# A change to a kernel

A Trainium2 kernel in raw Bass for eight cores. Each change is traced through the code before it is run; then its result is given, and at the end why.

## The inputs

From the reference program:

~~~python
D_MODEL = 1024
BATCH = 16
SEQ = 256
DEPTH = 2
DEC_BATCH = 4
DEC_SEQ = 1024
GRID_W = 64
GROUP_W = D_MODEL // 4
CONV_W = 31
CHUNK = 128
GMLP_HEADS = 4
GMLP_HD = GROUP_W // GMLP_HEADS
POOL_WINDOWS = (2, 4, 8, 16)
POOL_GROUPS = len(POOL_WINDOWS)
POOL_GW = GROUP_W // POOL_GROUPS
RET_HEADS = 4
RET_HD = GROUP_W // RET_HEADS
RET_CHUNK = 128
ROPE_BASE = 10000.0
D_FF = -(-8 * D_MODEL // (3 * 256)) * 256
IN_COLS = 11 * GROUP_W
EPS = 1e-6
F32 = jnp.float32
def setup_inputs(seed: int = 0) -> dict:
    key = jax.random.key(seed)
    ks = jax.random.split(key, 32)
    nrm = lambda k, shape, s: jax.random.normal(k, shape, F32) * s
    gam = 1.0 - 2.0 ** jnp.linspace(-5.0, -12.0, RET_HEADS, dtype=F32)
    logit = jnp.log(gam) - jnp.log1p(-gam)
    return {
        'x_prompt': nrm(ks[0], (BATCH, SEQ, D_MODEL), 1.0),
        'x_sample': nrm(ks[1], (DEC_BATCH, DEC_SEQ, D_MODEL), 1.0),
        'state_ret': nrm(ks[2], (DEC_BATCH, DEPTH, 2, RET_HEADS, RET_HD, RET_HD), 0.25),
        'c': nrm(ks[3], (DEC_BATCH, D_MODEL), 1.0),
        'c_ctx': nrm(ks[4], (D_MODEL,), 1.0),
        'w_ada': nrm(ks[5], (DEPTH, D_MODEL, 6 * D_MODEL), 0.5 * D_MODEL ** -0.5),
        'b_ada': nrm(ks[6], (DEPTH, 6 * D_MODEL), 0.02),
        'g_norm1': 1.0 + nrm(ks[7], (DEPTH, D_MODEL), 0.02),
        'g_norm2': 1.0 + nrm(ks[8], (DEPTH, D_MODEL), 0.02),
        'w_in': nrm(ks[9], (DEPTH, D_MODEL, IN_COLS), D_MODEL ** -0.5),
        'w_out': nrm(ks[10], (DEPTH, D_MODEL, D_MODEL), D_MODEL ** -0.5),
        'conv_dw': nrm(ks[11], (DEPTH, CONV_W, GROUP_W), CONV_W ** -0.5),
        'conv_b': nrm(ks[12], (DEPTH, GROUP_W), 0.02),
        'conv_ln_g': 1.0 + nrm(ks[13], (DEPTH, GROUP_W), 0.02),
        'conv_ln_b': nrm(ks[14], (DEPTH, GROUP_W), 0.02),
        'conv_pw': nrm(ks[15], (DEPTH, GROUP_W, GROUP_W), GROUP_W ** -0.5),
        'gmlp_ws': nrm(ks[16], (DEPTH, GMLP_HEADS, CHUNK, CHUNK), CHUNK ** -0.5),
        'gmlp_b': 1.0 + nrm(ks[17], (DEPTH, GMLP_HEADS, CHUNK), 0.02),
        'pool_w': nrm(ks[18], (DEPTH, POOL_GROUPS, POOL_GW, POOL_GW), POOL_GW ** -0.5),
        'pool_scale': 1.0 + nrm(ks[19], (DEPTH, GROUP_W), 0.02),
        'ret_decay': logit[None, None, :] + nrm(ks[20], (DEPTH, 2, RET_HEADS), 0.05),
        'w_ffn_in': nrm(ks[21], (DEPTH, D_MODEL, 2 * D_FF), D_MODEL ** -0.5),
        'w_ffn_out': nrm(ks[22], (DEPTH, D_FF, D_MODEL), D_FF ** -0.5),
        'g_final': 1.0 + nrm(ks[23], (D_MODEL,), 0.02),
    }
~~~

## The kernel

This version passes the check below. Parts that the changes do not touch are left out, as marked.

~~~python
import contextlib
import math
import numpy as np
import concourse.bass as bass
import concourse.mybir as mybir
from concourse.bass_utils import run_bass_kernel_spmd
F32 = mybir.dt.float32
BF16 = mybir.dt.bfloat16
ALU = mybir.AluOpType
AF = mybir.ActivationFunctionType
DEPTH = 2
DFF = 2816
EPS = 1e-6
FFN_ORDER = ([(j, half) for half in range(2) for j in range(4)] + [(j, half) for j in range(4, 22) for half in range(2)])
FIRST_MODS = (2, 3, 0, 1)
MODS = [(l, cc) for l in range(DEPTH) for cc in FIRST_MODS + tuple(range(4, 12))]
# ... lines 17 to 19 left out
NSLOT = 4
SLOTW = 4096
ACT_WORDS = 12416
ARENA_WORDS = 17792
POOL_W = (2, 4, 8, 16)
class Sig:
    def __init__(self, prog, name, step=1):
        self.sem = prog.stack.enter_context(prog.nc.semaphore(name))
        self.value = prog.counts.setdefault(name, {})
        self.final = prog.final
        self.step = step
        self.n = 0
    def mark(self, *key):
        self.n += self.step
        if self.final:
            assert self.value[key] == self.n, (key, self.n)
        else:
            assert key not in self.value, key
            self.value[key] = self.n
        return self.sem
    def at(self, *key):
        return self.value[key] if self.final else self.value.get(key, 1)
# ... lines 42 to 44 left out
class Arena:
# ... lines 46 to 53 left out
    def alloc(self, dtype, shape):
# ... lines 55 to 66 left out
        elif len(shape) == 4:
            ap = ap.rearrange("p (a b c) -> p a b c", a=shape[1], b=shape[2])
        elif len(shape) == 5:
# ... lines 70 to 111 left out
    return off, cur
SPBF_OFF, NB = _spbf_layout()
class Ring:
    def __init__(self, prog, name, tiles):
        self.tiles = tiles
        self.order = prog.counts.setdefault(name + "_order", {})
        self.final = prog.final
        self.n = 0
        self.full = Sig(prog, name + "_full")
        self.by_act = Sig(prog, name + "_by_act")
        self.by_dve = Sig(prog, name + "_by_dve")
    def take(self, e, *key):
        if not self.final:
            self.order[key] = self.n
            self.order[self.n] = key
        assert self.order[key] == self.n
        before = self.order.get(self.n - len(self.tiles))
        self.n += 1
        if before is not None:
            reader = self.by_dve if before in self.by_dve.value else self.by_act
            e.wait_ge(reader.sem, reader.at(*before))
        return self.of(*key)
    def of(self, *key):
        return self.tiles[self.order.get(key, 0) % len(self.tiles)]
# ... lines 136 to 142 stand in the diff
                 (('ada', l, 8), 3), (('ada', l, 9), 0), (('gu', l), 3), (('wo', l, 0), 0), (('wo', l, 1), 1),
                 (('ffi', l, 0), 2), (('ada', l, 10), 3), (('ffi', l, 1), 3), (('ffi', l, 2), 0), (('ada', l, 11), 1), (('ffi', l, 3), 1)]
        for jj in range(4, 11):
            if l == 0 and jj < 8:
                names.append((('ada', 1, FIRST_MODS[jj - 4]), (jj + 2) % 4))
            names.append((('ffi', l, jj), (jj + 2) % 4))
        names += [(('ffo', l, i // 8, i % 8), (1 + i) % 4) for i in range(16)]
        order += [(name, (slot + l) % 4) for name, slot in names]
    return order
def _chunk_row(name):
    kind, l = name[0], name[1]
    per_layer = {k: n // 2 for k, n, _ in CHUNK_KINDS}[kind]
    return l * per_layer + (name[-1] if len(name) > 2 else 0)
def _chunk_view(name, s):
    kind = name[0]
    if kind in ('rk', 'rq', 'gu'):
        return s.rearrange("p (kt t c) -> p kt t c", kt=8, t=4)
    if kind == 'pool':
        return s[:, 0:2048].rearrange("p (kt c) -> p kt c", kt=8)
    if kind == 'dg':
        return s[:, 0:3968].rearrange("p (k c) -> p k c", k=31)
    if kind == 'ffi':
        return s.rearrange("p (kt two c) -> p kt two c", kt=8, two=2)
    if kind == 'ffo':
        return s[:, 0:2816].rearrange("p (j c) -> p j c", j=22)
    return s.rearrange("p (kt c) -> p kt c", kt=8)
def _emit(counts, final):
    nc = bass.Bass("TRN2", target_bir_lowering=False)
    dram_in = lambda n, s: nc.dram_tensor(n, s, F32, kind="ExternalInput").ap()
# ... lines 172 to 176 left out
    d_w = {kind: dram_in("w_" + kind, [n, 128, words]) for kind, n, words in CHUNK_KINDS}
    words_of = {kind: words for kind, _, words in CHUNK_KINDS}
    d_y = nc.dram_tensor("yT", [1024, 1024], F32, kind="ExternalOutput").ap()
    d_st = nc.dram_tensor("st", [2, 128, 1024], F32, kind="ExternalOutput").ap()
    with contextlib.ExitStack() as st:
        prog = Prog(nc, st, counts, final)
        T = lambda name, shape, dt: st.enter_context(nc.sbuf_tensor(name, shape, dt))
        xT = T("xT_sb", [128, 8, 1024], F32)
        hT = T("hT", [128, 8, 1024], BF16)
        yT = T("yTm", [128, 8, 1024], BF16)
        wring = T("wring", [128, NSLOT, SLOTW], BF16)
        arena_t = T("arena", [128, ARENA_WORDS], F32)
# ... lines 189 to 198 left out
        mod_l = [T("mod%d" % i, [128, 48], F32) for i in range(2)]
# ... lines 200 to 208 left out
        ps = [st.enter_context(nc.psum_tensor("ps%d" % i, [128, 512], F32)) for i in range(8)]
        blk = st.enter_context(nc.Block())
        HS = [slice(0, 512), slice(512, 1024)]
# ... lines 212 to 227 left out
        A = Arena(arena_t, ARENA_WORDS)
# ... lines 229 to 250 left out
        acc = A.alloc(F32, [128, 2, 1024])
        A.reset()
        act = A.alloc(BF16, [128, 22, 1024])
        sgt = A.alloc(F32, [128, 2, 512])
        assert A.off <= ACT_WORDS, A.off
        A.reset()
        s_gmlp = A.alloc(F32, [128, 2, 1024])
        sg = A.alloc(BF16, [128, 2, 1024])
        raw_w = raw.rearrange("p a b c -> p (a b c)")
        sigt = raw_w.bitcast(F32).rearrange("p (a b) -> p a b", a=2)
        am = raw_w.rearrange("p (a b) -> p a b", a=2)
        kept = yT[:, 0:2, :].rearrange("p a b -> p (a b)").bitcast(F32).rearrange("p (a b) -> p a b", a=4)
        dpb = yT[:, 4:6, :]
        qd = [yT[:, t, :] for t in (2, 3, 6, 7)]
        o_sb = ntmp.rearrange("p (t h) c -> p t h c", t=2)
        ob = sqb[:, 0:4, :].rearrange("p (t h) c -> p t h c", t=2)
        rso = rs_n
        big = Ring(prog, "big", ps[0:3])
        duo = Ring(prog, "duo", ps[3:5])
        turn = Ring(prog, "turn", ps[5:7])
        solo = Ring(prog, "solo", ps[7:8])
        sp_in = Sig(prog, "sp_in", 16)
        tab_in = Sig(prog, "tab_in", 16)
        sb_in = Sig(prog, "sb_in", 16)
        rope_in = Sig(prog, "rope_in", 16)
# ... lines 276 to 284 stand in the diff
        dec_act = Sig(prog, "dec_act")
        sq_done = Sig(prog, "sq_done")
        ln_done = Sig(prog, "ln_done")
        rs_done = Sig(prog, "rs_done")
        h_done = Sig(prog, "h_done")
        o_sq = Sig(prog, "o_sq")
        rso_done = Sig(prog, "rso_done")
        s_bf = Sig(prog, "s_bf")
        c_bf = Sig(prog, "c_bf")
# ... lines 294 to 299 stand in the diff
        mask_done = Sig(prog, "mask_done")
        sq_pair = Sig(prog, "sq_pair")
        n_done = Sig(prog, "n_done")
        modA_done = Sig(prog, "modA_done")
        mod_done = Sig(prog, "mod_done")
        hbd_zero = Sig(prog, "hbd_zero")
        qd_done = Sig(prog, "qd_done")
        s_scaled = Sig(prog, "s_scaled")
        s_step = Sig(prog, "s_step")
        o_norm = Sig(prog, "o_norm")
        y_ret = Sig(prog, "y_ret")
        pad_zero = Sig(prog, "pad_zero")
        h_edge = Sig(prog, "h_edge")
        c_norm = Sig(prog, "c_norm")
        pool_d = Sig(prog, "pool_d")
        x_final = Sig(prog, "x_final")
        pool_step = Sig(prog, "pool_step")
# ... lines 317 to 322 stand in the diff
            i = chunk_no[name]
            return slot_in[slot_of[i]].sem, slot_in[slot_of[i]].at(i)
        def state_before(i):
            if i == 0:
                return Sbuf[:, 0, :]
            return Sbuf[:, 1 + i // 2 % 2, :] if i % 2 else kept[:, i // 2 - 1, :]
# ... lines 329 to 336 stand in the diff
            for kt in range(8):
                for g in range(4):
                    ins = e.matmul(prow[g * 32:(g + 1) * 32, 0:128].rearrange("p (q j) -> p q j", q=4), lhsT=silu_c[:, kt, :],
                                   rhs=wv[:, kt, :, g, :], start=(kt == 0), stop=(kt == 7), tile_position=(0, g * 32), skip_group_check=True)
            ins.then_inc(duo.full.mark('mod', l, cc), 1)
        def pe_stats(e, l, w, half):
            pst = solo.take(e, 'stats', l, w, half)
            for kt in range(0, 8, 2):
                e.wait_ge(sq_pair.sem, sq_pair.at(l, w, half, kt))
                ins = e.matmul(pst[:], lhsT=ones_bf[:], rhs=sqb[:, kt, :], start=(kt == 0), stop=(kt == 6))
            ins.then_inc(solo.full.mark('stats', l, w, half), 1)
        def pe_project(e, wv_kt, l, w, half, *key, fine=False):
            pst = big.take(e, *key)
            if not fine:
                e.wait_ge(h_done.sem, h_done.at(l, w, half, 7))
            for kt in range(8):
                if fine:
                    e.wait_ge(h_done.sem, h_done.at(l, w, half, kt))
                ins = e.matmul(pst[:], lhsT=wv_kt(kt), rhs=hT[:, kt, HS[half]], start=(kt == 0), stop=(kt == 7))
            ins.then_inc(big.full.mark(*key), 1)
        def pe_rope(e, l, u):
            s, h, half = UNITS[u]
            e.wait_ge(big.by_dve.sem, big.by_dve.at('qk', l, s, h, half))
            ps2 = duo.take(e, 'rope', l, u)
            e.matmul(ps2[:], lhsT=ident, rhs=raw[:, 0, u % 2, :], start=True, stop=False)
            e.matmul(ps2[:], lhsT=Pm, rhs=raw[:, 1, u % 2, :], start=False, stop=True).then_inc(duo.full.mark('rope', l, u), 1)
        def pe_heads(e, l):
            for u, (s, h, half) in enumerate(UNITS):
                name = ('rk', l) if s == 0 else ('rq', l)
                if half == 0 and h == 0:
                    e.wait_ge(*w_here(name))
                wv = wview(name)
                pe_project(e, lambda kt: wv[:, kt, h, :], l, 0, half, 'qk', l, s, h, half, fine=(s == 0 and h == 0))
# ... lines 370 to 375 left out
                if u in (10, 13):
                    pe_mod(e, l, 4 + (u - 10) // 3)
            pe_rope(e, l, 15)
        def pe_pool_proj(e, l):
            wv = wview(('pool', l))
            e.wait_ge(*w_here(('pool', l)))
            for ti in range(2):
                for half in range(2):
                    pe_project(e, lambda kt: wv[:, kt, ti * 128:(ti + 1) * 128], l, 0, half, 'p', l, ti, half)
        def pe_key_transpose(e, l):
            e.wait_ge(duo.by_act.sem, duo.by_act.at('rope', l, 15))
            for h in range(4):
# ... lines 388 to 390 left out
                for c in range(8):
                    cs = slice(c * 128, (c + 1) * 128)
                    ins = e.transpose(out=pT[:, cs], in_=QK[:, 0, h, cs], identity=ident)
                ins.then_inc(turn.full.mark('tp', l, h), 1)
        def pe_values(e, l):
            wv = wview(('vv', l))
            e.wait_ge(*w_here(('vv', l)))
            for c in range(8):
                pst = big.take(e, 'vv', l, c)
                for kt in range(8):
                    ins = e.matmul(pst[:], lhsT=hT[:, kt, c * 128:(c + 1) * 128], rhs=wv[:, kt, :], start=(kt == 0), stop=(kt == 7))
# ... lines 402 to 415 left out
        def pe_conv_proj(e, l):
            cv = wview(('conv', l))
            e.wait_ge(*w_here(('conv', l)))
# ... lines 419 to 427 left out
        def pe_scores(e, l, c):
            cs = slice(c * 128, (c + 1) * 128)
            ps2 = [duo.take(e, 'att', l, c, d) for d in range(2)]
            for h in range(4):
                for d in range(2):
                    r = slice(d * 64, (d + 1) * 64)
                    ins = e.matmul(ps2[d][:, h * 128:(h + 1) * 128], lhsT=QK[r, 0, h, cs], rhs=QK[r, 1, h, cs], start=True, stop=True,
                                   tile_position=(d * 64, 0))
                    if h == 3:
                        ins.then_inc(duo.full.mark('att', l, c, d), 1)
        def pe_taps(e, l, c, part):
            ti, half = (c // 2) % 2, c // 4
            if c % 2 == 0 and part == 0:
                if c < 4:
                    e.wait_ge(*w_here(('dg', l, ti)))
# ... lines 443 to 445 left out
            dg = wview(('dg', l, ti))
            k0 = (c % 2) * 16 + part * 8
# ... lines 448 to 452 left out
        def pe_read_out(e, l, c):
            cs = slice(c * 128, (c + 1) * 128)
            oc = slice((c % 4) * 128, (c % 4 + 1) * 128)
# ... lines 456 to 458 left out
            e.wait_ge(duo.by_dve.sem, duo.by_dve.at('att', l, c, 1))
            for ti in range(2):
# ... lines 461 to 463 left out
                for part in range(3):
                    for hl in range(2):
                        h = 2 * ti + hl
                        v_h = vv[:, c, 256 + h * 64:256 + (h + 1) * 64]
                        lhsT, rhs = ((Sb[:, c, h, :], qd[h][:, cs]), (v_h, am[:, c % 2, h * 128:(h + 1) * 128]),
                                     (v_h, am[:, c % 2, 512 + h * 128:512 + (h + 1) * 128]))[part]
                        ins = e.matmul(psO[hl * 64:(hl + 1) * 64, oc], lhsT=lhsT, rhs=rhs, start=(part == 0), stop=(part == 2),
# ... lines 471 to 497 left out
        def pe_attention(e, l):
            pe_scores(e, l, 0)
            for c in range(8):
                pe_taps(e, l, c, 0)
                if c == 0:
                    pe_mod(e, l, 6)
                elif c == 4:
                    pe_c_mean(e, l, 0)
                elif c == 5:
                    pe_o_mean(e, l, 1, 0)
                elif c == 6:
# ... lines 509 to 512 left out
                if c == 2:
                    pe_mod(e, l, 7)
                elif c == 3:
                    pe_mod(e, l, 8)
                elif c == 4:
                    pe_o_mean(e, l, 0, 0)
                elif c == 5:
                    pe_c_var(e, l, 0)
                elif c == 6:
                    pe_o_var(e, l, 1, 0)
                    pe_mod(e, l, 9)
                pe_read_out(e, l, c)
        def pe_gate(e, l, ti, half):
            pst = duo.take(e, 'gate', l, ti, half)
# ... lines 527 to 531 left out
            ins.then_inc(duo.full.mark('gate', l, ti, half), 1)
# ... lines 533 to 537 left out
        def pe_gated(e, l):
            gu = wview(('gu', l))
            e.wait_ge(*w_here(('gu', l)))
# ... lines 541 to 565 left out
        def pe_out_proj(e, l):
            wv = [wview(('wo', l, hh)) for hh in range(2)]
            for half in range(2):
# ... lines 569 to 572 left out
                for ct in range(8):
                    if half == 0 and ct % 4 == 0:
                        e.wait_ge(*w_here(('wo', l, ct // 4)))
                    pst = big.take(e, 'wo', l, half, ct)
                    for kt in range(8):
                        ins = e.matmul(pst[:], lhsT=wv[ct // 4][:, kt, (ct % 4) * 128:(ct % 4 + 1) * 128], rhs=yT[:, kt, HS[half]],
# ... lines 579 to 582 left out
                    elif half == 0 and ct in (5, 6):
                        pe_pw(e, l, 1, ct - 5)
                    elif half == 1 and ct == 2:
                        pe_stats(e, l, 1, 0)
                    elif half == 1 and ct == 5:
                        pe_mod(e, l, 10)
        def pe_ffn(e, l):
            for n, (j, half) in enumerate(FFN_ORDER):
                wv = wview(('ffi', l, j // 2))
                cols = slice(j % 2 * 128, (j % 2 + 1) * 128)
                if j % 2 == 0 and half == 0:
                    e.wait_ge(*w_here(('ffi', l, j // 2)))
                pe_project(e, lambda kt: wv[:, kt, 0, cols], l, 1, half, 'G', l, j, half, fine=(j == 0))
                if n == 0:
                    pe_stats(e, l, 1, 1)
                pe_project(e, lambda kt: wv[:, kt, 1, cols], l, 1, half, 'Up', l, j, half, fine=(j == 0))
                if n == 6:
                    pe_mod(e, l, 11)
                elif l == 0 and n in (11, 15, 19, 23):
                    pe_mod(e, 1, FIRST_MODS[n // 4 - 2])
            for half in range(2):
                e.wait_ge(big.by_dve.sem, big.by_dve.at('Up', l, 21, half))
                for ct in range(8):
                    wv = wview(('ffo', l, half, ct))
                    e.wait_ge(*w_here(('ffo', l, half, ct)))
                    pst = big.take(e, 'ffo', l, half, ct)
                    for j in range(22):
                        ins = e.matmul(pst[:], lhsT=wv[:, j, :], rhs=act[:, j, HS[half]], start=(j == 0), stop=(j == 21))
                    ins.then_inc(big.full.mark('ffo', l, half, ct), 1)
                    if half == 1 and ct == 0:
                        pe_stats(e, l + 1, 0, 0)
# ... lines 614 to 622 stand in the diff
                pe_pool_proj(e, l)
                pe_key_transpose(e, l)
                pe_values(e, l)
                pe_conv_proj(e, l)
                pe_attention(e, l)
                pe_gated(e, l)
                pe_out_proj(e, l)
                pe_ffn(e, l)
            pe_stats(e, 2, 0, 1)
        def x_ready(e, l, w, half, kt):
            if l == 0 and w == 0:
                e.wait_ge(x_in[half][kt].sem, x_in[half][kt].at())
            elif w == 1:
                e.wait_ge(big.by_dve.sem, big.by_dve.at('wo', l, half, kt))
            else:
                e.wait_ge(big.by_dve.sem, big.by_dve.at('ffo', l - 1, half, kt))
        def act_sq(e, l, w, half, kt):
            x_ready(e, l, w, half, kt)
            if half:
                e.wait_ge(solo.full.sem, solo.full.at('stats', l, w, 0))
            e.activation(out=sqb[:, kt, :], in_=xT[:, kt, HS[half]], func=AF.Square).then_inc(sq_done.mark(l, w, half, kt), 1)
        def act_rs(e, l, w, half):
            e.wait_ge(solo.full.sem, solo.full.at('stats', l, w, half))
            e.activation(out=rs_n[:, half, :], in_=solo.of('stats', l, w, half)[:], func=AF.Ln, bias=EPS, scale=1.0).then_inc(
# ... lines 647 to 649 left out
        def act_shift(e, l, w, half, kt):
# ... lines 651 to 653 left out
            e.activation(out=hT[:, kt, HS[half]], in_=ntmp[:, kt % 4, :], func=AF.Identity,
# ... lines 655 to 669 left out
        def act_heads(e, l):
            for u, (s, h, half) in enumerate(UNITS):
# ... lines 672 to 676 left out
                e.wait_ge(duo.full.sem, duo.full.at('rope', l, u))
                e.activation(out=QK[:, s, h, HS[half]], in_=duo.of('rope', l, u)[:], func=AF.Copy).then_inc(
                    duo.by_act.mark('rope', l, u), 1)
# ... lines 680 to 682 left out
        def act_pool_values(e, l):
            if l == 0:
                e.wait_ge(pad_zero.sem, pad_zero.at('p'))
            for ti in range(2):
                for half in range(2):
                    e.wait_ge(big.full.sem, big.full.at('p', l, ti, half))
                    e.activation(out=pp[:, ti, 2 * half:2 * half + 2, 8:264],
                                 in_=big.of('p', l, ti, half)[:].rearrange("p (s x) -> p s x", s=2), func=AF.Copy).then_inc(
                        big.by_act.mark('p', l, ti, half), 1)
            for c in range(8):
                e.wait_ge(big.full.sem, big.full.at('vv', l, c))
                e.activation(out=vv[:, c, :], in_=big.of('vv', l, c)[:], func=AF.Copy).then_inc(big.by_act.mark('vv', l, c), 1)
        def act_state(e, l, i):
# ... lines 696 to 701 left out
            for d in range(2):
                r = slice(d * 64, (d + 1) * 64)
                c = 7 - i if d else i
                e.activation(out=Sb[r, c, :, :], in_=src[r, :].rearrange("p (h x) -> p h x", h=4), func=AF.Copy,
# ... lines 706 to 723 left out
        def act_c_bf(e, l, half):
# ... lines 725 to 727 left out
            e.activation(out=lnb[:], in_=acc[:, :, HS[half]], func=AF.Copy).then_inc(c_bf.mark(l, half), 1)
# ... lines 729 to 733 left out
        def act_o_out(e, l, ti, half):
            e.wait_ge(turn.full.sem, turn.full.at('o', l, ti, half))
            e.activation(out=o_sb[:, ti, half, :], in_=turn.of('o', l, ti, half)[:], func=AF.Copy)
            e.activation(out=ob[:, ti, half, :], in_=turn.of('o', l, ti, half)[:], func=AF.Copy).then_inc(
# ... lines 738 to 765 left out
        def act_pw(e, l, half, to):
            e.wait_ge(solo.full.sem, solo.full.at('pw', l, half, to))
            e.wait_ge(st_out.sem, st_out.at(l))
            e.activation(out=yT[:, to, HS[half]], in_=solo.of('pw', l, half, to)[:], func=AF.Copy).then_inc(
                solo.by_act.mark('pw', l, half, to), 1)
        def act_pm(e, l, ti, half):
            e.wait_ge(turn.full.sem, turn.full.at('pm', l, ti, half))
            e.activation(out=yT[:, 4 + ti, HS[half]], in_=turn.of('pm', l, ti, half)[:], func=AF.Identity,
# ... lines 774 to 807 left out
        def act_norm2_front(e, l):
            for kt in range(8):
                act_sq(e, l, 1, 0, kt)
            act_rs(e, l, 1, 0)
            for kt in range(8):
                act_shift(e, l, 1, 0, kt)
                act_sq(e, l, 1, 1, kt)
        def act_ffn(e, l):
            for n, (j, half) in enumerate(FFN_ORDER):
                if n == 0:
                    act_rs(e, l, 1, 1)
                e.wait_ge(big.full.sem, big.full.at('G', l, j, half))
                if n >= 2:
                    e.wait_ge(big.by_dve.sem, big.by_dve.at('Up', l, *FFN_ORDER[n - 2]))
                e.activation(out=sgt[:, n % 2, :], in_=big.of('G', l, j, half)[:], func=AF.Silu).then_inc(
                    big.by_act.mark('G', l, j, half), 1)
                if n < 4:
                    act_shift(e, l, 1, 1, 2 * n)
                    act_shift(e, l, 1, 1, 2 * n + 1)
            if l == 0:
                act_decay(e, 1)
            for kt in range(8):
                act_sq(e, l + 1, 0, 0, kt)
            act_rs(e, l + 1, 0, 0)
            for kt in range(8):
# ... lines 833 to 840 stand in the diff
            e.activation(out=lgcol[:], in_=SP('rdcol'), func=AF.Exp, scale=-1.0)
            e.activation(out=lgb[:], in_=SP('rdb'), func=AF.Exp, scale=-1.0).then_inc(lg_exp.mark(), 1)
            e.wait_ge(lg_exp.sem, lg_exp.at())
            e.activation(out=lgcol[:], in_=lgcol[:], func=AF.Ln, bias=1.0)
            e.activation(out=lgb[:], in_=lgb[:], func=AF.Ln, bias=1.0).then_inc(lg_ln.mark(), 1)
# ... lines 846 to 852 stand in the diff
                act_heads(e, l)
                act_pool_values(e, l)
                act_conv_gate(e, l)
                act_attention(e, l)
                act_norm2_front(e, l)
                act_ffn(e, l)
            act_rs(e, 2, 0, 1)
        def dve_mod_fin(e, l, cc):
            e.wait_ge(duo.full.sem, duo.full.at('mod', l, cc))
            i = MODS.index((l, cc))
            if i >= 2:
                e.wait_ge(mod_done.sem, mod_done.at(*MODS[i - 2]))
            e.transpose(out=mod_t[:, i % 2, :], in_=duo.of('mod', l, cc)[:, 0:128]).then_inc(duo.by_dve.mark('mod', l, cc), 1)
            e.wait_ge(duo.by_dve.sem, duo.by_dve.at('mod', l, cc))
            e.tensor_tensor(out=mod_l[l][:, cc * 4:cc * 4 + 4], in0=mod_t[:, i % 2, :].rearrange("p (q j) -> p q j", q=4)[:, :, 0],
                            in1=spc('b_fm', 48 * l + cc * 4, 4), op=ALU.add).then_inc(mod_done.mark(l, cc), 1)
            if cc in (3, 9):
                w = cc // 9
                e.wait_ge(mod_done.sem, mod_done.at(l, cc))
                e.scalar_tensor_tensor(out=modA_l[l][:, 8 * w:8 * w + 8], in0=mod_l[l][:, 8 + 24 * w:16 + 24 * w], scalar=1.0,
                                       in1=spc('g2' if w else 'g1', 8 * l, 8), op0=ALU.add, op1=ALU.mult).then_inc(
                    modA_done.mark(l, w), 1)
        def dve_pairs(e, l, w, half, *kts):
            for kt in kts:
# ... lines 877 to 892 left out
        def dve_decay(e, l):
            for d in range(2):
                for h in range(4):
                    hs = slice(h * 128, (h + 1) * 128)
# ... lines 897 to 901 left out
        def dve_heads(e, l):
            e.wait_ge(cs_in.sem, cs_in.at(l))
            for u, (s, h, half) in enumerate(UNITS):
# ... lines 905 to 914 left out
                if u in (10, 13):
                    dve_mod_fin(e, l, 4 + (u - 10) // 3)
# ... lines 917 to 945 left out
        def dve_pool_diff(e, l, ti):
            for gl, src in ((0, pA), (1, pB)):
                r = slice(gl * 64, (gl + 1) * 64)
# ... lines 949 to 995 left out
        def dve_ret_out(e, l, half):
            for ti in range(2):
                e.wait_ge(o_norm.sem, o_norm.at(l, ti, half))
                e.wait_ge(big.by_act.sem, big.by_act.at('sg', l, ti, half))
                e.tensor_tensor(out=yT[:, 6 + ti, HS[half]], in0=o_sb[:, ti, half, :], in1=sg[:, ti, HS[half]], op=ALU.mult).then_inc(
                    y_ret.mark(l, ti, half), 1)
        def dve_gate(e, l, ti, half):
            e.wait_ge(duo.full.sem, duo.full.at('gate', l, ti, half))
            e.tensor_tensor(out=s_gmlp[:, ti, HS[half]].rearrange("p (c i) -> p c i", c=4),
                            in0=duo.of('gate', l, ti, half)[:].rearrange("p (c i) -> p c i", c=4),
                            in1=spc('gb_tab', (l * 2 + ti) * 128, 128).unsqueeze(1).to_broadcast([128, 4, 128]),
                            op=ALU.add).then_inc(duo.by_dve.mark('gate', l, ti, half), 1)
        def dve_u(e, l, ti, half):
            e.wait_ge(big.full.sem, big.full.at('u', l, ti, half))
            e.wait_ge(duo.by_dve.sem, duo.by_dve.at('gate', l, ti, half))
            e.tensor_tensor(out=yT[:, 2 + ti, HS[half]], in0=big.of('u', l, ti, half)[:], in1=s_gmlp[:, ti, HS[half]], op=ALU.mult).then_inc(
                big.by_dve.mark('u', l, ti, half), 1)
        def dve_attention(e, l):
            e.wait_ge(mask_done.sem, mask_done.at(l, 'seg'))
            for c in range(8):
                for d in range(2):
                    e.wait_ge(duo.full.sem, duo.full.at('att', l, c, d))
                    e.tensor_tensor(out=am[:, c % 2, d * 512:(d + 1) * 512], in0=duo.of('att', l, c, d)[:], in1=dmaskT[:, d, :],
                                    op=ALU.mult).then_inc(duo.by_dve.mark('att', l, c, d), 1)
                if c == 0:
                    dve_mod_fin(e, l, 6)
                elif c == 1:
                    dve_pool_diff(e, l, 1)
                elif c == 3:
                    dve_mod_fin(e, l, 7)
                elif c == 4:
                    dve_mod_fin(e, l, 8)
                    dve_pool_diff(e, l, 0)
                elif c == 5:
                    dve_c_mean(e, l, 0)
                    dve_o_mean(e, l, 0, 0)
                elif c == 6:
                    dve_o_mean(e, l, 1, 0)
        def dve_gated(e, l):
            dve_c_norm(e, l, 0)
            dve_o_norm(e, l, 0)
            dve_mod_fin(e, l, 9)
# ... lines 1038 to 1049 left out
        def dve_out_proj(e, l):
            for ct in range(8):
# ... lines 1052 to 1054 left out
                elif ct == 3:
                    dve_o_norm(e, l, 1)
                elif ct == 4:
# ... lines 1058 to 1065 left out
            dve_mod_fin(e, l, 10)
# ... lines 1067 to 1071 left out
        def dve_ffn(e, l):
            for n, (j, half) in enumerate(FFN_ORDER):
                if n < 4:
                    dve_scale(e, l, 1, 1, 2 * n)
                    dve_scale(e, l, 1, 1, 2 * n + 1)
                e.wait_ge(big.full.sem, big.full.at('Up', l, j, half))
                e.wait_ge(big.by_act.sem, big.by_act.at('G', l, j, half))
                e.tensor_tensor(out=act[:, j, HS[half]], in0=big.of('Up', l, j, half)[:], in1=sgt[:, n % 2, :], op=ALU.mult).then_inc(
                    big.by_dve.mark('Up', l, j, half), 1)
                if n == 6:
                    dve_mod_fin(e, l, 11)
                elif l == 0 and n in (11, 15, 19, 23):
                    dve_mod_fin(e, 1, FIRST_MODS[n // 4 - 2])
            if l == 0:
                dve_decay(e, 1)
            for ct in range(8):
                dve_residual(e, l, 0, ct, 'ffo', 40)
                if ct % 2 and ct > 1:
                    dve_pairs(e, l + 1, 0, 0, ct - 3)
            dve_pairs(e, l + 1, 0, 0, 6)
            for ct in range(8):
                dve_residual(e, l, 1, ct, 'ffo', 40)
                if ct in (6, 7):
                    dve_pairs(e, l + 1, 0, 1, *((0, 2) if ct == 6 else (4, 6)))
                for kt in {1: (0, 1), 2: (2, 3), 3: (4, 5), 4: (6, 7)}.get(ct, ()):
                    if l == 0:
# ... lines 1098 to 1103 stand in the diff
            e.memset(ones_bf[:], 1.0 / 1024.0)
            e.memset(ones256[:], 1.0 / 256.0)
            e.memset(hbd[:], 0.0).then_inc(hbd_zero.mark(), 1)
            e.wait_ge(hbd_zero.sem, hbd_zero.at())
            e.memset(hbd[0:64, 0:64], 1.0 / 64.0)
            e.memset(hbd[64:128, 64:128], 1.0 / 64.0).then_inc(const_set.mark(), 1)
            e.memset(hcp[:], 0.0).then_inc(pad_zero.mark('h'), 1)
            e.memset(pp[:], 0.0).then_inc(pad_zero.mark('p'), 1)
            e.wait_ge(sp_in.sem, sp_in.at())
            e.wait_ge(lg_ln.sem, lg_ln.at())
            e.tensor_scalar(out=lgcol[:], in0=lgcol[:], scalar1=-1.0, scalar2=None, op0=ALU.mult)
# ... lines 1115 to 1124 stand in the diff
                dve_heads(e, l)
                dve_keys_queries(e, l)
                dve_conv_gate(e, l)
                dve_attention(e, l)
                dve_gated(e, l)
                dve_out_proj(e, l)
                dve_ffn(e, l)
            for kt in range(8):
                dve_final(e, 1, kt)
        def chunk_read(name):
            kind, l = name[0], name[1]
            if kind == 'ada':
                return duo.full.sem, duo.full.at('mod', l, name[2])
            last = {'rk': lambda: ('qk', l, 0, 3, 1), 'rq': lambda: ('qk', l, 1, 3, 1), 'pool': lambda: ('p', l, 1, 1),
                    'vv': lambda: ('vv', l, 7), 'conv': lambda: ('a1', l, 1, 1), 'dg': lambda: ('conv', l, name[2], 1),
                    'gu': lambda: ('u', l, 1, 1), 'wo': lambda: ('wo', l, 1, 4 * name[2] + 3),
                    'ffi': lambda: ('Up', l, 2 * name[2] + 1, 1), 'ffo': lambda: ('ffo', l) + name[2:]}[kind]()
            return big.full.sem, big.full.at(*last)
        def pool_load(e, i):
            name = chunks[i]
            n = words_of[name[0]]
# ... lines 1146 to 1151 stand in the diff
            e.wait_ge(big.by_act.sem, big.by_act.at('p', l, 1, 1))
            for ti in range(2):
                e.tensor_scalar(out=pp[:, ti, 1:4, 0:8], in0=pp[:, ti, 0:3, 256:264], scalar1=flag, scalar2=None,
                                op0=ALU.mult).then_inc(pool_step.mark(l, ti, 'e0'), 1)
                e.tensor_scalar(out=pp[:, ti, 0:3, 264:272], in0=pp[:, ti, 1:4, 8:16], scalar1=flag, scalar2=None,
                                op0=ALU.mult).then_inc(pool_step.mark(l, ti, 'e1'), 1)
        def pool_windows(e, l, ti):
            if ti:
                pool_edges(e, l)
            pv = pp[:, ti]
            if ti:
                e.wait_ge(pool_step.sem, pool_step.at(l, 1, 'e1'))
            else:
                e.wait_ge(pool_d.sem, pool_d.at(l, 1, 1))
            e.tensor_tensor(out=pA[:, :, 1:272], in0=pv[:, :, 1:272], in1=pv[:, :, 0:271], op=ALU.add).then_inc(
                pool_step.mark(l, ti, 2), 1)
            e.wait_ge(pool_step.sem, pool_step.at(l, ti, 2))
            e.tensor_tensor(out=pB[:, :, 2:271], in0=pA[:, :, 1:270], in1=pA[:, :, 3:272], op=ALU.add).then_inc(
                pool_step.mark(l, ti, 4), 1)
            e.wait_ge(pool_step.sem, pool_step.at(l, ti, 4))
            if ti:
                e.tensor_tensor(out=pA[:, :, 4:269], in0=pB[:, :, 2:267], in1=pB[:, :, 6:271], op=ALU.add).then_inc(
                    pool_step.mark(l, ti, 8), 1)
                e.wait_ge(pool_step.sem, pool_step.at(l, ti, 8))
                e.tensor_tensor(out=pB[:, :, 8:264], in0=pA[:, :, 4:260], in1=pA[:, :, 12:268], op=ALU.add).then_inc(
                    pool_step.mark(l, ti, 16), 1)
                e.wait_ge(pool_step.sem, pool_step.at(l, ti, 16))
            for gl, src in ((0, pA), (1, pB)):
                r = slice(gl * 64, (gl + 1) * 64)
                for side in range(2):
                    x = slice(8 + 248 * side, 16 + 248 * side)
                    ins = e.tensor_tensor(out=src[r, :, x], in0=src[r, :, x], in1=edge_tab[r, ti, :, side, :], op=ALU.mult)
                ins.then_inc(pool_step.mark(l, ti, 'edge', gl), 1)
        @blk.gpsimd
        def gpsimd(e):
# ... lines 1187 to 1198 stand in the diff
                if i in windows_after:
                    pool_windows(e, *windows_after[i])
        @blk.sync
        def sync(e):
            small_cols = SP32_OFF['gb_tab'][0]
            e.dma_start(out=sp[:, 0:small_cols], in_=d_sp[:, 0:small_cols]).then_inc(sp_in.mark(), 16)
            xTd = d_x.rearrange("(kt p) t -> p kt t", p=128)
# ... lines 1206 to 1212 stand in the diff
                e.dma_start(out=cs_t, in_=d_tabs.rearrange("p (a b) -> p a b", a=2)).then_inc(cs_in.mark(l), 16)
                if l == 0:
                    for kt in range(8):
# ... lines 1216 to 1221 stand in the diff
                e.dma_start(out=d_st[l].rearrange("p (a b) -> p a b", a=4), in_=kept).then_inc(st_out.mark(l), 16)
            yTd = d_y.rearrange("(kt p) t -> p kt t", p=128)
            for half in range(2):
                for kt in range(8):
                    e.wait_ge(x_final.sem, x_final.at(half, kt))
                    e.dma_start(out=yTd[:, kt, HS[half]], in_=xT[:, kt, HS[half]]).then_inc(y_out.mark(half, kt), 16)
            e.wait_ge(st_out.sem, st_out.at(DEPTH - 1))
            e.wait_ge(y_out.sem, y_out.at(1, 7))
    return nc
def build_program():
    counts = {}
    _emit(counts, final=False)
    return _emit(counts, final=True)
def _lay_out_weights(inp):
    f32 = np.float32
    ada = np.asarray(inp['w_ada'], f32).reshape(2, 8, 128, 12, 512).transpose(0, 3, 2, 1, 4)
    win = np.asarray(inp['w_in'], f32).reshape(2, 8, 128, 2816).transpose(0, 2, 1, 3)
    ret = win[..., 1280:].reshape(2, 128, 8, 6, 4, 64)
    wo = np.asarray(inp['w_out'], f32).reshape(2, 8, 128, 2, 512).transpose(0, 3, 2, 1, 4)
    ffi = np.asarray(inp['w_ffn_in'], f32).reshape(2, 8, 128, 2, 11, 256).transpose(0, 4, 2, 1, 3, 5)
    ffo = np.asarray(inp['w_ffn_out'], f32).reshape(2, 22, 128, 8, 128).transpose(0, 3, 2, 1, 4)
    dw = np.asarray(inp['conv_dw'], f32).reshape(2, 31, 2, 128)
    dg = np.zeros((2, 2, 128, 31, 128), f32)
    p = np.arange(128)
    dg[:, :, p, :, p] = dw.transpose(3, 0, 2, 1)
    parts = dict(ada=ada, rk=ret[:, :, :, (1, 3)].transpose(0, 1, 2, 4, 3, 5), rq=ret[:, :, :, (0, 2)].transpose(0, 1, 2, 4, 3, 5),
# ... lines 1248 to 1339 left out
    for core in range(8):
# ... lines 1341 to 1367 left out
def kernel(**inputs):
# ... lines 1369 to 1377 left out
    for core in range(4):
        y_prompt[4 * core:4 * core + 4] = np.asarray(r[core]['yT']).T.reshape(4, 256, 1024)
# ... lines 1380 to 1382 left out
    for core in range(4, 8):
        y_sample[core - 4] = np.asarray(r[core]['yT']).T
    return (y_prompt, y_sample, new_state)
~~~

## The check

Each version is built for the chip and then run in the instruction-level simulator with its race detector on. The run must end, and the outputs must be finite and agree with the reference within bounds. A version can fail by a data race, a semaphore race, a deadlock, NaN or inf, wrong values, a read of memory that it has not written, or a refusal by the build. The simulator fills memory that was never written with NaN and refuses most reads of bytes that still belong to an earlier tile. The race detector takes semaphore waits and drains, with what follows from them, as order. Queue order serves between TensorE's matmuls and transposes, except in the row-tile case below; on another engine it does not order a compute instruction's write after an earlier compute instruction's read, whatever the distance. It also counts as data races, when nothing orders them, two engines on one PSUM bank and 32-partition quadrant, reads included; two matmuls from different row tiles of one tiling mode into one bank and quadrant; and two Pool instructions in which different Q7 cores both read or both write the same 16 partitions, the cores being counted from each operand's start partition. A wait on an engine's compute instruction covers its earlier compute instructions. Most reads of SBUF or PSUM bytes last written under another tensor's name are refused, padding included.

## Change 1, to the kernel above

~~~diff
--- before.py
+++ after.py
@@ -136,7 +136,7 @@
 CHUNK_KINDS = (('ada', 24, 4096), ('rk', 2, 4096), ('rq', 2, 4096), ('pool', 2, 2048), ('vv', 2, 4096), ('conv', 2, 4096),
                ('dg', 4, 3968), ('gu', 2, 4096), ('wo', 4, 4096), ('ffi', 22, 4096), ('ffo', 16, 2816))
 def _chunk_order():
-    order = [(('ada', 0, cc), s) for s, cc in enumerate(FIRST_MODS)]
+    order = []
     for l in range(DEPTH):
         names = [(('rk', l), 0), (('rq', l), 1), (('ada', l, 4), 2), (('ada', l, 5), 3), (('pool', l), 2), (('vv', l), 3),
                  (('conv', l), 0), (('dg', l, 0), 1), (('dg', l, 1), 2), (('ada', l, 6), 3), (('ada', l, 7), 0),
@@ -276,9 +276,11 @@
         x_in = [[Sig(prog, "x_in%d_%d" % (half, kt), 16) for kt in range(8)] for half in range(2)]
         cs_in = Sig(prog, "cs_in", 16)
         s0_in = Sig(prog, "s0_in", 16)
+        f_in = [[Sig(prog, "f_in%d_%d" % (i, part), 16) for part in range(2)] for i in range(4)]
         slot_in = [Sig(prog, "slot_in%d" % s, 16) for s in range(NSLOT)]
         st_out = Sig(prog, "st_out", 16)
         y_out = Sig(prog, "y_out", 16)
+        f_act = Sig(prog, "f_act")
         silu_done = Sig(prog, "silu_done")
         lg_exp = Sig(prog, "lg_exp")
         lg_ln = Sig(prog, "lg_ln")
@@ -294,6 +296,7 @@
         c_sq = Sig(prog, "c_sq")
         rsc_done = Sig(prog, "rsc_done")
         hs_done = Sig(prog, "hs_done")
+        f_dve = Sig(prog, "f_dve")
         const_set = Sig(prog, "const_set")
         lg_done = Sig(prog, "lg_done")
         lg128_done = Sig(prog, "lg128_done")
@@ -317,6 +320,13 @@
         chunks = [name for name, _ in _chunk_order()]
         slot_of = [slot for _, slot in _chunk_order()]
         chunk_no = {name: i for i, name in enumerate(chunks)}
+        arena_bf = arena_t[:, 8192:12288].bitcast(BF16)
+        first_f = [t.rearrange("p (kt c) -> p kt c", kt=8) for t in (
+            arena_t[:, 0:4096], arena_t[:, 4096:8192], yT.rearrange("p a b -> p (a b)").bitcast(F32),
+            hT.rearrange("p a b -> p (a b)").bitcast(F32))]
+        first_b = [t.rearrange("p (kt c) -> p kt c", kt=8) for t in (
+            arena_bf[:, 0:4096], arena_bf[:, 4096:8192], wring[:, 3, :], wring[:, 2, :])]
+        KT = [slice(0, 4), slice(4, 8)]
         def wview(name):
             return _chunk_view(name, wring[:, slot_of[chunk_no[name]], :])
         def w_here(name):
@@ -329,8 +339,15 @@
         def step_done(l, i):
             return (turn.by_dve.sem, turn.by_dve.at('U', l, i // 2)) if i % 2 else (s_step.sem, s_step.at(l, i))
         def pe_mod(e, l, cc):
-            wv = wview(('ada', l, cc)).rearrange("p kt (q g j) -> p kt q g j", q=4, g=4)
-            e.wait_ge(*w_here(('ada', l, cc)))
+            if l == 0 and cc < 4:
+                i = FIRST_MODS.index(cc)
+                wv = first_b[i]
+                e.wait_ge(f_dve.sem, f_dve.at(i))
+                e.wait_ge(f_act.sem, f_act.at(i))
+            else:
+                wv = wview(('ada', l, cc))
+                e.wait_ge(*w_here(('ada', l, cc)))
+            wv = wv.rearrange("p kt (q g j) -> p kt q g j", q=4, g=4)
             if (l, cc) == (0, FIRST_MODS[0]):
                 e.wait_ge(silu_done.sem, silu_done.at())
             prow = duo.take(e, 'mod', l, cc)
@@ -614,9 +631,8 @@
         @blk.tensor
         def tensor(e):
             e.wait_ge(const_set.sem, const_set.at())
-            pe_mod(e, 0, FIRST_MODS[0])
             pe_stats(e, 0, 0, 0)
-            for cc in FIRST_MODS[1:]:
+            for cc in FIRST_MODS:
                 pe_mod(e, 0, cc)
             for l in range(DEPTH):
                 pe_heads(e, l)
@@ -833,8 +849,15 @@
                 if l == 0:
                     act_shift(e, 1, 0, 0, kt)
                 act_sq(e, l + 1, 0, 1, kt)
+        def act_first(e, i):
+            e.wait_ge(f_in[i][1].sem, f_in[i][1].at())
+            e.activation(out=first_b[i][:, KT[1]], in_=first_f[i][:, KT[1]], func=AF.Copy).then_inc(f_act.mark(i), 1)
         @blk.scalar
         def scalar(e):
+            for i in range(4):
+                for part in range(2):
+                    e.dma_start(out=first_f[i][:, KT[part]], in_=d_w['ada'][_chunk_row(('ada', 0, FIRST_MODS[i]))][:, part * 2048:(part + 1) * 2048],
+                                max_dma_last_dim=8192).then_inc(f_in[i][part].mark(), 16)
             e.wait_ge(sp_in.sem, sp_in.at())
             e.wait_ge(const_set.sem, const_set.at())
             e.activation(out=silu_c[:, :, 0], in_=SP('cvec'), func=AF.Silu).then_inc(silu_done.mark(), 1)
@@ -846,7 +869,10 @@
             for kt in range(8):
                 act_sq(e, 0, 0, 0, kt)
             act_rs(e, 0, 0, 0)
+            act_first(e, 0)
             act_decay(e, 0)
+            for i in (1, 2, 3):
+                act_first(e, i)
             for kt in range(8):
                 act_shift(e, 0, 0, 0, kt)
             for l in range(DEPTH):
@@ -1098,6 +1124,9 @@
                         dve_scale(e, 1, 0, 0, kt)
                     else:
                         dve_final(e, 0, kt)
+        def dve_first(e, i):
+            e.wait_ge(f_in[i][0].sem, f_in[i][0].at())
+            e.tensor_copy(out=first_b[i][:, KT[0]], in_=first_f[i][:, KT[0]]).then_inc(f_dve.mark(i), 1)
         @blk.vector
         def vector(e):
             e.memset(silu_c[:], 0.0)
@@ -1115,10 +1144,16 @@
             e.tensor_scalar(out=lgb[:], in0=lgb[:], scalar1=-1.0, scalar2=None, op0=ALU.mult).then_inc(lg_done.mark(), 1)
             e.wait_ge(lg_done.sem, lg_done.at())
             e.tensor_scalar(out=lg128[:], in0=lgcol[:], scalar1=128.0, scalar2=None, op0=ALU.mult).then_inc(lg128_done.mark(), 1)
+            dve_first(e, 0)
             dve_pairs(e, 0, 0, 0, 0, 2, 4, 6)
+            dve_first(e, 1)
             dve_decay(e, 0)
-            for cc in FIRST_MODS:
-                dve_mod_fin(e, 0, cc)
+            dve_mod_fin(e, 0, FIRST_MODS[0])
+            dve_first(e, 2)
+            dve_mod_fin(e, 0, FIRST_MODS[1])
+            dve_first(e, 3)
+            dve_mod_fin(e, 0, FIRST_MODS[2])
+            dve_mod_fin(e, 0, FIRST_MODS[3])
             for kt in range(8):
                 dve_scale(e, 0, 0, 0, kt)
             for l in range(DEPTH):
@@ -1146,6 +1181,8 @@
             before = [k for k in range(i) if slot_of[k] == slot_of[i]]
             if before:
                 e.wait_ge(*chunk_read(chunks[before[-1]]))
+            elif chunks[i][0] == 'ada':
+                e.wait_ge(duo.full.sem, duo.full.at('mod', 0, FIRST_MODS[3]))
             e.dma_start(out=wring[:, slot_of[i], 0:n], in_=d_w[name[0]][_chunk_row(name)], max_dma_last_dim=8192).then_inc(
                 slot_in[slot_of[i]].mark(i), 16)
         def pool_edges(e, l):
@@ -1187,12 +1224,12 @@
             windows_after = {chunk_no[('dg' if ti else 'ada', l, 1 if ti else 8)]: (l, ti) for l in range(DEPTH) for ti in range(2)}
             rope_cols = SPBF_OFF['ident'][0]
             for i in range(len(chunks)):
-                if i == 1:
-                    e.wait_ge(x_in[0][4].sem, x_in[0][4].at())
+                if i == 0:
+                    e.wait_ge(f_in[1][1].sem, f_in[1][1].at())
                 elif chunks[i] == ('rq', 0):
                     e.wait_ge(x_in[1][4].sem, x_in[1][4].at())
                 pool_load(e, i)
-                if i == 3:
+                if i == 0:
                     e.dma_start(out=sb[:, rope_cols:NB], in_=d_bf[:, rope_cols:NB]).then_inc(rope_in.mark(), 16)
                 elif chunks[i] == ('rq', 0):
                     e.dma_start(out=sb[:, 0:rope_cols], in_=d_bf[:, 0:rope_cols]).then_inc(sb_in.mark(), 16)
@@ -1206,7 +1243,7 @@
             for kt in range(8):
                 e.dma_start(out=xT[:, kt, HS[0]], in_=xTd[:, kt, HS[0]]).then_inc(x_in[0][kt].mark(), 16)
             e.dma_start(out=sp[:, small_cols:NS], in_=d_sp[:, small_cols:NS]).then_inc(tab_in.mark(), 16)
-            e.wait_ge(*w_here(('ada', 0, FIRST_MODS[3])))
+            e.wait_ge(f_in[3][1].sem, f_in[3][1].at())
             for l in range(DEPTH):
                 if l:
                     e.wait_ge(hs_done.sem, hs_done.at(l - 1, 1, 1))
@@ -1216,6 +1253,8 @@
                         e.dma_start(out=xT[:, kt, HS[1]], in_=xTd[:, kt, HS[1]]).then_inc(x_in[1][kt].mark(), 16)
                 if l:
                     e.wait_ge(big.full.sem, big.full.at('ffo', l - 1, 1, 7))
+                else:
+                    e.wait_ge(duo.full.sem, duo.full.at('mod', 0, FIRST_MODS[3]))
                 e.dma_start(out=Sbuf[:, 0, :], in_=d_s0[:, l, :]).then_inc(s0_in.mark(l), 16)
                 for i in (1, 3, 5, 7):
                     e.wait_ge(*step_done(l, i))
~~~

### Trace

1. Hunks in order.
 - `_chunk_order`: the four first `ada` chunks leave the ring, so chunk 0 is ('rk',0).
 - New semaphores: `f_in` (4×2, DMA, step 16), `f_act`, `f_dve`.
 - Views: `first_f` covers arena words 0:4096 and 4096:8192, then `yT` and `hT` as fp32. `first_b` covers the two halves of arena 8192:12288 as bf16, then wring slots 3 and 2.
 - `pe_mod`: for l=0, cc<4 it reads `first_b` after `f_dve` and `f_act`.
 - TensorE: `pe_stats(0,0,0)` now precedes all four mods.
 - ScalarE: eight DMAs at its head, plus `act_first` casts of kt 4:8.
 - VectorE: `dve_first` casts of kt 0:4, interleaved with `dve_mod_fin`.
 - `pool_load`: an `ada` chunk first in its slot waits for the last first-mod.
 - Pool: other pacing waits, and `rope_in` moves to i=0.
 - Sync: the `cs_t` wait becomes `f_in[3][1]`, and layer 0's `Sbuf` load waits for the last first-mod.

2. Sizes. `yT` and `hT` are 8·1024 bf16 = 4096 fp32 words, and 8·512 = 4096 fits `kt=8`. `arena_bf` is 4096 words = 8192 bf16, two halves of 4096. A wring slot is 4096 bf16. Each view becomes [128, 8, 512], and `"p kt (q g j) -> p kt q g j", q=4, g=4` gives j=32, as the ring view did. No tensor grows, so there is no space sum. Ten semaphores are added; the Trainium skill's overview gives 256 per core, and the printed signals number far fewer.

3. The DMA operands. `out=first_f[i][:, KT[part]]` is [128,4,512]. `in_` is [128,2048], from a [128,4096] row. Is a rank mismatch refused? Both name 2048 elements per partition in the same order, contiguous on both sides. Elsewhere the code gives both sides equal shapes (`d_tabs.rearrange("p (a b) -> p a b", a=2)`), which proves habit rather than a rule. The Trainium skill's DMA page reports copies with the two sides' dims split differently and takes the engine count from each pattern's slowest dim, here 128 on both. Whether the builder compares shapes is not printed, so this stays a residual risk. There is no dtype cast (fp32 to fp32), so issue from ScalarE is legal. `max_dma_last_dim` is an argument the passing code already gives.

4. Casts. `tensor_copy` and `activation(... func=AF.Copy)` read fp32 SBUF and write bf16 SBUF, legal on both engines. `act_first(i)` waits `f_in[i][1]`, and `dve_first(i)` waits `f_in[i][0]`. Each `f_in` signal carries one DMA, so 16 means all its data landed. VectorE writes kt 0:4 and ScalarE kt 4:8, which are disjoint. `pe_mod` waits both marks before reading eight kt. Everything it reads is therefore written.

5. Arena overlap. Could something written early, such as `pp`, `hcp`, `sqb`, `dmaskT` or `cs_t`, lie in words 0:12288? The allocations at 229 to 250 are left out. What is printed: `act` takes 22·1024/2 = 11264 words and `sgt` 1024, together 12288, exactly the staged range. `pp` is zeroed once while layer 1 still needs its outer edges after layer 0's FFN wrote `act`, so it cannot be inside. Likewise `hcp` is cleared only at the start. `sqb` is filled for the next norm while FFN matmuls read `act`. `dve_decay(e, 1)` runs after the last `Up` with `act` still being read. `cs_t` for layer 1 is loaded after `hs_done(0,1,1)` and must survive the FFN. These uses all place the buffers outside.

6. `Sbuf` is the exception: layer 1's load waits for the last `ffo`, which suggests it shares the `act` range. Layer 0 now has `e.wait_ge(duo.full.sem, duo.full.at('mod', 0, FIRST_MODS[3]))`. That mark follows TensorE's waits on `f_dve` 4 and `f_act` 4 and its own reads of every `first_b`. Staging reads and writes are all before the load.

7. wring. The first chunks are rk slot 0, rq slot 1, ('ada',0,4) slot 2, ('ada',0,5) slot 3. Slots 2 and 3 hold `first_b[3]` and `first_b[2]`. Both chunks have empty `before` and kind `ada`, so the new `elif` applies to each. Slots 0 and 1 are unstaged. Later chunks find a predecessor and wait on `chunk_read`. No remaining lookup asks for ('ada',0,0..3): `windows_after` uses 8 and `w_here` is bypassed in `pe_mod`.

8. hT reuse. `act_shift(0,0,0,kt)` writes `hT` after ScalarE itself read it in `act_first(3)`; ScalarE queue order does not order that pair. Its waits are at 651 to 653, left out. It reads `ntmp`, which `dve_scale` produces after `dve_mod_fin(e, 0, FIRST_MODS[3])`. That finisher waits `duo.full`, whose increment followed TensorE's wait on `f_act.at(3)` and `f_dve.at(3)`. The data dependence through `n_done` therefore carries the order; the passing kernel needs that wait for `ntmp` anyway.

9. yT and the low arena. Heads write `raw` after `big.full` of a `qk` projection and QK after `duo.full` of `rope`. Both follow all four mods on TensorE, hence all casts. `kept` and `qd` in `yT` come later still, so VectorE's own write-after-read is ordered through TensorE.

10. Deadlock, by queue.
 - ScalarE: DMAs, `sp_in`, `const_set`, the lg chain, `act_sq`, `act_rs`. The last needs TensorE stats, now first on TensorE, needing `dve_pairs`.
 - VectorE: before the pairs only `dve_first(0)` is new, needing a DMA already issued.
 - Mod 0 needs `f_act` 1, issued before `act_decay`, and `f_dve` 1.
 - Mod 2 needs the bank of mod 0, released by `dve_mod_fin`; `dve_first(2)` follows that finisher.
 - Mod 3 needs mod 1's finisher and then `dve_first(3)`, in that order on VectorE.
 - Keeping all finishers before `dve_first(2)` would have locked; the interleave avoids it.

11. Pool and sync. Pool waits `f_in[1][1]` at i=0, already issued. At rq it waits `x_in[1][4]`, which sync issues after `f_in[3][1]` and before its `Sbuf` wait. At chunk 2 it waits for mod 3, which needs no ring chunk. `rope_in` comes earlier and `sb_in` still follows rq. No cycle appears.

12. Semaphore marks. `f_act` and `f_dve` are each incremented by one engine in order 0 to 3. `MODS` still begins with the four mods, so `dve_mod_fin` indices and `duo` order hold. `silu_done` is still waited on in the first mod. `solo` and `duo` banks are separate, so moving stats first collides with nothing.

13. Weighing. No printed line gives a race, a cycle or an unwritten read. The riskiest new access is fp32 staging in `hT` against `act_shift`, closed by TensorE's `e.wait_ge(f_act.sem, f_act.at(i))` feeding `duo.full` into the finisher. What remains is a builder shape check on the new DMAs, or an unseen arena layout. The forecast is a pass.

Verdict before the run: it passes the check (chance of passing: 70 in 100).

### Result

The version passed the check. It also gave the right result on a Trainium2 chip.

## Why change 1 passed

A near version failed with a data race:

~~~text
RaceCondition: Single-core race (core 0)
WRITE(arena) without proper synchronization with prior op WRITE(arena) which is DVE instruction #17, but this WRITE is only synchronized with DVE instructions through #0. The current op is SDMA packets on HWDGE queue of SP (qSPDynamicHW) engines 0,1,2,3,4,5,6,7,8,9,10,11,12,13,14,15 (#19 on engine 0).
Prior Instruction I-7076 : DVE TensorCopy out=[dt.bfloat16@arena_set+20480:[[35584, 128], [1, 2048]]] in=[dt.float32@arena_set+4096:[[17792, 128], [1, 2048]]]  update:S[f_dve]++1
[cut]
~~~

From that version to this one:

~~~diff
--- before.py
+++ after.py
@@ -632,7 +632,6 @@
         def tensor(e):
             e.wait_ge(const_set.sem, const_set.at())
-            pe_mod(e, 0, FIRST_MODS[0])
             pe_stats(e, 0, 0, 0)
-            for cc in FIRST_MODS[1:]:
+            for cc in FIRST_MODS:
                 pe_mod(e, 0, cc)
             for l in range(DEPTH):
@@ -1255,4 +1254,6 @@
                 if l:
                     e.wait_ge(big.full.sem, big.full.at('ffo', l - 1, 1, 7))
+                else:
+                    e.wait_ge(duo.full.sem, duo.full.at('mod', 0, FIRST_MODS[3]))
                 e.dma_start(out=Sbuf[:, 0, :], in_=d_s0[:, l, :]).then_inc(s0_in.mark(l), 16)
                 for i in (1, 3, 5, 7):
~~~

The place most easily broken is layer 0's load into `Sbuf[:, 0, :]`. The first two of the four staged modulation chunks use arena words 0 to 12287, and the near version's message shows an SP DMA writing bytes of that staging. Its prior write is bf16 element 20480 onward, 2048 elements: words 10240 to 11263, the first half of `first_b[1]`, written by `dve_first(e, 1)`. On SP, counted from 0, DMA #19 is the `Sbuf` load: one `sp` load, eight `xT`, one `sp`, `cs_t`, eight `xT`, then `Sbuf`. The near version gave that load no wait on VectorE.

Here `e.wait_ge(duo.full.sem, duo.full.at('mod', 0, FIRST_MODS[3]))` stands before it. That mark follows TensorE's waits on every `f_dve` and `f_act` and its reads of every `first_b`, so all staging is over. The rule is the check's: waits, with what follows from them, are order.

The other hunk matters too. `act_first(e, 0)` stands after `act_rs`, which waits for the stats. With `pe_mod` ahead of `pe_stats`, TensorE would wait for `f_act` 0 while ScalarE waits for TensorE: a deadlock by the code, which the near version's message does not show.

The trace in hindsight. Step 6 decided the near version's race: it inferred the overlap from layer 1's wait on the last `ffo` and closed it with the new `duo.full` wait. Step 10 closed the cycle with "stats, now first on TensorE".

Step 3's support is weak: "copies with the two sides' dims split differently" comes from that page's list of cases that timed out, on another chip generation. The pass settles the doubt: the builder takes [128,4,512] from [128,2048].

Steps 5, 6, 8 and 9 rested partly on left-out lines, among them the arena layout and the waits in `act_shift`. The message confirms that the `Sbuf` load meets the staging; the pass found no conflict elsewhere. The recounts hold: 11264 + 1024 = 12288 words, and ten added semaphores.

To carry over. When start-up data is staged in memory that later buffers share, check that each DMA into that memory waits for the last reader of the staging, and that no engine's first wait needs a cast queued behind that engine's own later work.
